# A change to a kernel

A Trainium2 kernel in raw Bass. Each change is traced through the code before it is run; then its result is given, and at the end why.

## The inputs

From the reference program:

~~~python
D_MODEL = 1024
BATCH = 1
SEQ = 256
DEPTH = 1
CHUNK = 64
HEAD_DIM = 64
N_HEADS_SB = 4
N_HEADS_CH = 8
CONV_CH = 256
CONV_WIDTH = 3
N_PREV_CHUNKS = 8
BAND = (N_PREV_CHUNKS + 1) * CHUNK
REL_CLIP = 128
Q_BLOCK = 128
D_SB = N_HEADS_SB * HEAD_DIM
D_CH = N_HEADS_CH * HEAD_DIM
D_MIX = D_SB + D_CH + CONV_CH
D_IN = 3 * D_SB + 3 * D_CH + 3 * CONV_CH
N_OUT_GROUPS = D_MIX // HEAD_DIM
D_FF = ((8 * D_MODEL // 3 + 255) // 256) * 256
EPS = 1e-6
GMLP_WIDTH = 768
GMLP_GROUPS = 4
GMLP_GROUP_DIM = GMLP_WIDTH // GMLP_GROUPS
GMLP_CHUNK = 128
HEADS_PER_GROUP = 4
DILATED_GROUPS = ((128, 1), (512, 4), (2048, 16))
N_ATTN_GROUPS = 3
N_ATTN_HEADS = N_ATTN_GROUPS * HEADS_PER_GROUP
ATTN_WIDTH = N_ATTN_HEADS * HEAD_DIM
ATTN_OUT_WIDTH = HEADS_PER_GROUP * HEAD_DIM
ATTN_BLOCK = 128
ROPE_THETA = 500000.0
ROT_DIM = HEAD_DIM // 4
N_BRANCHES = 2
IN_WIDTH = 2 * GMLP_WIDTH + 3 * ATTN_WIDTH + N_BRANCHES * D_MODEL
D_FF_2 = 2816
_drawn_inputs = setup_inputs
def setup_inputs(seed=0):
    out = dict(first_inputs(seed))
    for name, value in second_inputs(seed + 1).items():
        if name != "x":
            out[name + "_2"] = value
    return out
def setup_inputs(seed=0):
    import zlib
    import numpy as np
    out = dict(_drawn_inputs(seed))
    spreads = {}
    factors = {'q_norm_w': 4.219,
     'k_norm_w': 5.337,
     'out_norm_w': 3.388,
     'ffn_norm_w': 4.665,
     'mix_norm_g_2': 7.198,
     'gmlp_norm_g_2': 27.676,
     'ffn_norm_g_2': 16.537,
     'conv_b_2': 47.222,
     'final_norm_g_2': 8.111,
     'b_spatial_2': 3.419}
    for name, (base, spread) in spreads.items():
        noise = np.random.default_rng([zlib.crc32(name.encode()), seed]).standard_normal(out[name].shape)
        drawn = base * np.exp(spread * noise) if base else spread * noise
        out[name] = __import__('jax').numpy.asarray(drawn.astype(out[name].dtype))
    for name, factor in factors.items():
        out[name] = (out[name] * factor).astype(out[name].dtype)
    return out
~~~

## The kernel

This version passes the check below. Parts that the changes do not touch are left out, as marked.

~~~python
from contextlib import ExitStack
import numpy as np
import concourse.bass as bass
from concourse import mybir
F32 = mybir.dt.float32
F32R = mybir.dt.float32r
I32 = mybir.dt.int32
ALU = mybir.AluOpType
ACT = mybir.ActivationFunctionType
AX = mybir.AxisListType
P = 128
T = 256
TT = T // P
# ... lines 14 to 29 left out
GMLP = 768
GG = 4
GD = GMLP // GG
NG = 3
DILATION = (1, 4, 16)
HG = 4
# ... lines 36 to 60 left out
U_OUT2 = U_WA + GMLP // P // 2
# ... lines 62 to 70 left out
for _name, _n in (("out_norm", KT), ("ffn_norm", KT), ("mix_norm", KT), ("ffn_norm2", KT),
                  ("gmlp_norm", GMLP // P), ("q_norm", 1), ("k_norm", 1), ("conv1", 6),
# ... lines 73 to 80 left out
PT_BLOCKS = 2 * NG * 3
# ... lines 82 to 108 left out
for _r in range(HG // 2):
    for _i in range(PT_BANKS):
        PLAN[2 + _i].append(("pt2", _r, _i))
    PLAN[7].append(("o2", _r))
# ... lines 113 to 131 left out
def use(bank, what):
    return PLAN[bank].index(what)
# ... lines 134 to 144 left out
def full_count(bank, what):
    uses = [w for w in PLAN[bank] if (bank, w) not in END_UNIT]
    return uses.index(what) + 1
# ... lines 148 to 162 left out
def build(nc, A, out):
    with ExitStack() as ctx:
        def sb(name, shape, dt=F32, scope=ctx):
            return scope.enter_context(nc.sbuf_tensor(name, shape, dt))
# ... lines 167 to 185 left out
        after = sb("after", [P, P], F32R)
# ... lines 187 to 201 left out
        Z = sb("Z", [P, H_SB, 3 * P], scope=s1)
        E = sb("E", [P, H_SB, 3 * P], scope=s1)
        S1 = sb("S1", [P, 2, 3 * P], scope=s1)
        PT1 = sb("PT1", [P, 2, 3 * P], scope=s1)
        Y = sb("Y", [P, TT, D_SB + D_CH + D_CV], scope=s1)
        hc = sb("hc", [P, 2, T + 2], scope=s1)
        Eh = sb("Eh", [P, H_SB, 3 * P], F32R, scope=s1)
        El = sb("El", [P, H_SB, 3 * P], F32R, scope=s1)
        pairs = sb("pairs", [P, P], F32R, scope=s1)
        s1.close()
        sg = ExitStack()
        sb("before_G", [P, LEAD], scope=sg)
        G = sb("G", [P, FF_K, 2, T], F32R, scope=sg)
        sg.close()
        sp_ = ExitStack()
        PT2 = sb("PT2", [P, PT_BLOCKS * P], scope=sp_)
        rtmp = sb("rtmp", [P, 4, TT * 2 * HG * 8], scope=sp_)
        sp_.close()
        s2 = ExitStack()
        sb("before_gates", [P, LEAD], scope=s2)
        gates = sb("gates", [P, 2, KT, T], scope=s2)
        sx = ExitStack()
        sb("before_mx", [P, 8], scope=sx)
        mx = sb("mx", [P, KT, 2, T], F32R, scope=sx)
        mh, ml = mx[:, :, 0, :], mx[:, :, 1, :]
        sx.close()
        qk2 = sb("qk2", [P, TT, WIDE], scope=s2)
        v2 = sb("v2", [P, TT, ATT], scope=s2)
        vg = sb("vg", [P, TT, GMLP], scope=s2)
        qT2 = sb("qT2", [P, NG, 2, T], scope=s2)
        kT2 = sb("kT2", [P, NG, 2, T], scope=s2)
        ga = sb("ga", [P, 2, T], scope=s2)
        ua = sb("ua", [P, 2, T], scope=s2)
        us = sb("us", [P, 2, T], scope=s2)
        ac = sb("ac", [P, 2, T + 2], scope=s2)
        wsp = sb("wsp", [P, GG, P], scope=s2)
        bsp = sb("bsp", [P, GMLP // P, P], scope=s2)
        sm = ExitStack()
        mi = sb("mi", [P, 3 * P], I32, scope=sm)
        mj = sb("mj", [P, 3 * P], I32, scope=sm)
        sm.close()
        sa = ExitStack()
        S2 = sb("S2", [P, HG, NG, 3 * P], scope=sa)
        mask2 = sb("mask2", [P, NG, 3 * P], scope=sa)
        sa.close()
        xt = sb("xt", [P, TT, D], scope=s2)
        final_gain = sb("final_gain", [P, D], scope=s2)
        s2.close()
        cv = sq[:, 0:2, :]
        g_in = sq[:, 2:4, :]
        rb2 = side[:, 0, :]
        sq_parts = (None, yx[:, 0, :, :], yx[:, 0, :, :], hx[:, 0, :, :])
        minus_f, after_f, pairs_f = E[:, 0, 0:P], E[:, 0, P:2 * P], E[:, 1, 0:P]
        ysq = yx[:, 0:2, :, :]
        uT = sq
        xg = sq[:].rearrange("p k t -> p (k t)").rearrange("p (t d) -> p t d", t=TT)
        psum = ctx.enter_context(nc.psum_tensor("psum", [P, 8, 512], F32))
        bank = [psum[:, b, :] for b in range(8)]
        piece_loaded = [sem(f"piece_loaded{q}") for q in range(len(PIECES))]
        first_hi, piece_hi, piece_lo = sem("first_hi"), sem("piece_hi"), sem("piece_lo")
        unit_loaded = [sem(f"unit_loaded{s}") for s in range(RING)]
        unit_hi, unit_lo, unit_used = sem("unit_hi"), sem("unit_lo"), sem("unit_used")
        psum_full = [sem(f"psum_full{b}") for b in range(8)]
        psum_free = [sem(f"psum_free{b}") for b in range(8)]
        x_loaded = [sem(f"x_loaded{c}") for c in range(len(X_CHUNKS))]
        cols_loaded, bias_loaded = sem("cols_loaded"), sem("bias_loaded")
        wsp_loaded, bsp_loaded, pos_loaded = sem("wsp_loaded"), sem("bsp_loaded"), sem("pos_loaded")
        wsp_masked = sem("wsp_masked")
        h_hi, h_lo = sem("h_hi"), sem("h_lo")
        squares, folded, r_ready = sem("squares"), sem("folded"), sem("r_ready")
        sq_hi, sq_lo = sem("sq_hi"), sem("sq_lo")
        consts, mask_iota, mask_mod, masks2_done = sem("consts"), sem("mask_iota"), sem("mask_mod"), sem("masks2_done")
        pool_order, act_order, dve_order = sem("pool_order"), sem("act_order"), sem("dve_order")
        side_ready, gate_side, up_side = sem("side_ready"), sem("gate_side"), sem("up_side")
        x_done, qk_sq = sem("x_done"), sem("qk_sq")
        stats_b, root_b, qk_normed = sem("stats_b"), sem("root_b"), sem("qk_normed")
        z_soft, z_sp, z_w = sem("z_soft"), sem("z_sp"), sem("z_w")
        signs, z_hi, z_lo = sem("signs"), sem("z_hi"), sem("z_lo")
        s1_max, s1_exp = sem("s1_max"), sem("s1_exp")
        pv_done = sem("pv_done")
        y_squared, y_sq, y_root = sem("y_squared"), sem("y_sq"), sem("y_root")
        ysq_hi, ysq_lo, y_gained, y_ready = sem("ysq_hi"), sem("ysq_lo"), sem("y_gained"), sem("y_ready")
        y_normed, y_hi, cv_tap = sem("y_normed"), sem("y_hi"), sem("cv_tap")
        gate_scaled, gate_tap, gate_in, gate_act = sem("gate_scaled"), sem("gate_tap"), sem("gate_in"), sem("gate_act")
        g_prod, g_hi, g_lo = sem("g_prod"), sem("g_hi"), sem("g_lo")
        rope_in, rope_ready, q2_ready = sem("rope_in"), sem("rope_ready"), sem("q2_ready")
        s2_max, s2_exp, p2_normed = sem("s2_max"), sem("s2_exp"), sem("p2_normed")
        gates_done = sem("gates_done")
        gv_sq, gv_root, gv_normed, gv_act = sem("gv_sq"), sem("gv_root"), sem("gv_normed"), sem("gv_act")
        gu_in, u_done = sem("gu_in"), sem("u_done")
        ya_ready, ya_hi, ya_lo, yb_hi = sem("ya_ready"), sem("ya_hi"), sem("ya_lo"), sem("yb_hi")
        merged, m_hi, m_lo = sem("merged"), sem("m_hi"), sem("m_lo")
        gain_loaded, final_sq, final_part = sem("gain_loaded"), sem("final_sq"), sem("final_part")
        final_root, final_r, rest_ready = sem("final_root"), sem("final_r"), sem("rest_ready")
        out_ready, stored = sem("out_ready"), sem("stored")
        block = ctx.enter_context(nc.Block())
        def bc(ap, axis, n):
            dims = [list(d) for d in ap.ap]
            return bass.AP(tensor=ap.tensor, offset=ap.offset, ap=dims[:axis] + [[0, n]] + dims[axis:])
        def col(name, j=0):
            if name == "attn_norm":
                return attn_gain[:, j:j + 1]
            return cols[:, COLS[name] + j:COLS[name] + j + 1]
        def full(eng, b, what):
            if (b, what) in END_UNIT:
                eng.wait_ge(unit_used, END_UNIT[b, what] + 1)
            else:
                eng.wait_ge(psum_full[b], full_count(b, what))
        def free(eng, b, what):
            if use(b, what):
                eng.wait_ge(psum_free[b], use(b, what))
        def freed(eng, b, what):
            eng.wait_ge(psum_free[b], use(b, what) + 1)
# ... lines 315 to 317 left out
        def side_of_job(name, j):
            return KT + 2 * F2.index(name) + j
# ... lines 320 to 328 left out
        def pv_read(eng, h):
            if h % 4 == 3:
                full(eng, PVB[h // 4], ("pvb", h // 4))
# ... lines 332 to 406 left out
        def _(act):
# ... lines 408 to 412 left out
            def split(u):
# ... lines 414 to 419 left out
                act.copy(whi[s][:], raw[s][:]).then_inc(unit_hi, 1)
            def split_piece(q):
                u, a, b = PIECES[q]
                act.wait_ge(unit_loaded[u % RING] if b == UNIT else piece_loaded[q], 16)
                act.copy(whi[u % RING][:, a:b], raw[u % RING][:, a:b]).then_inc(unit_hi if b == UNIT else piece_hi, 1)
# ... lines 425 to 430 left out
            def root(n):
                b = STATS_BANK[n]
                full(act, b, ("stats", n))
                act.activation(rb[:], bank[b][:, 0:T], ACT.Sqrt, bias=EPS, scale=(-1.0 if n else 1.0) / D)\
                   .then_inc(psum_free[b], 1)
            def squares_high(n):
                act.wait_ge(folded, n + 1)
                act.copy(sq_parts[n][:, 0, :], sq[:, 0, :]).then_inc(sq_hi, 1)
            def evac_tokens(blk, name, t, dst):
                b = job_banks(blk, name)[t]
                full(act, b, (("in1", "in2")[blk - 1], name))
                act.activation(dst, bank[b][:], ACT.Copy, scale=rcol[:, t:t + 1]).then_inc(psum_free[b], 1)
# ... lines 443 to 445 left out
            def side_half(name, j):
                b = BANKS2[name][j]
                full(act, b, ("in2", name))
                if name != F2[0]:
                    before = F2[F2.index(name) - 1]
                    freed(act, BANKS2[before][j], ("in2", before))
                act.copy(side[:, j, :], bank[b][:, T:2 * T]).then_inc(side_ready, 1)
            def side_tile(what, f):
                b = 4 + f % 4
                full(act, b, (what, f))
                act.copy(side[:, f % 2, :], bank[b][:, T:2 * T]).then_inc(side_ready, 1)
# ... lines 457 to 495 left out
            def b_evac_pt(h):
                full(act, 6 + h % 2, ("ptb", h))
                if h >= 2:
                    pv_read(act, h - 2)
                act.copy(PT1[:, h % 2, :], bank[6 + h % 2][:, 0:3 * P]).then_inc(psum_free[6 + h % 2], 1)
            def b_gains(j):
                for r in range(2):
                    b, tile = 2 + 2 * j + r, (qTb, kTb)[j]
                    full(act, b, (("tqb", r), ("tkb", r))[j])
                    act.activation(tile[:, 2 * r:2 * r + 2, :], bank[b][:], ACT.Copy,
                                   scale=(qgain[:], col("k_norm"))[j]).then_inc(psum_free[b], 1)
# ... lines 507 to 514 left out
            def y_square(i):
# ... lines 516 to 522 left out
                else:
                    full(act, 7, ("tcv", 0))
# ... lines 525 to 532 left out
            def y_high(i):
                full(act, TY[i], ("ty", i))
# ... lines 535 to 538 left out
            def stick_square():
                full(act, 5, ("pva", 0))
# ... lines 541 to 543 left out
                act.copy(ysq[:, 0, :, :], y_scr(3)).then_inc(ysq_hi, 1)
            def stick_root():
                full(act, 6, ("ysum", 0))
                act.activation(y_scr(3), bank[6][:].rearrange("p (j t) -> p j t", j=2), ACT.Sqrt, bias=EPS, scale=1.0 / HD)\
                   .then_inc(psum_free[6], 1)
            def stick_high():
                for j in range(2):
# ... lines 551 to 554 left out
                    act.copy(yh[:, j, :], y_scr(3)[:, j, :]).then_inc(y_hi, 1)
            def qkv_cols(name, t):
                c = ("qb", "kb", "vb").index(name) * D_CH
                return qkv_b[:, t, c:c + D_CH]
            for n in range(1, len(IN1)):
# ... lines 560 to 581 left out
                if n == 5:
                    split(7)
                    act.copy(minus[:], minus_f)
                    act.copy(pairs[:], pairs_f)
                    act.copy(after[:], after_f).then_inc(signs, 1)
# ... lines 587 to 609 left out
                if n == 9:
                    full(act, 0, ("in1", "va"))
                    for t in range(TT):
                        ins = act.activation(v_a[:, t, :], bank[0][:, t * UF:(t + 1) * UF], ACT.Copy, scale=rcol[:, t:t + 1])
                    ins.then_inc(psum_free[0], 1)
# ... lines 615 to 620 left out
                if n == 10:
# ... lines 622 to 625 left out
                    act.copy(Eh[:], E[:]).then_inc(z_hi, 1)
# ... lines 627 to 662 left out
            def ff_high(blk, i):
                act.wait_ge(g_prod, 1 + FF_STEPS * blk + i)
                act.copy(G[:, 2 * i:2 * i + 2, 0, :], ua[:]).then_inc(g_hi, 1)
            def ff(blk, U, n):
# ... lines 667 to 670 left out
                    for j in range(2):
                        c = 8 * i + 4 * j
                        ins = act.activation(ga[:, j, :], ac[:, j, 2:T + 2], ACT.Identity, bias=col("conv2", c + 3),
                                             scale=col("conv2", c + 2))
                    ins.then_inc(gate_tap, 1)
                for i in range(FF_STEPS):
                    split(U + 2 * i + 2)
                    if i == 0:
                        squares_high(n)
                    if i > 0:
                        gate_act_of(blk, i - 1)
                    full(act, 0, (gate, i))
                    act.copy(side[:], psum[:, 0:2, T:2 * T]).then_inc(gate_side, 1)
                    if i > 0:
                        ff_high(blk, i - 1)
                    split(U + 2 * i + 3)
                    if blk == 1 and i > 0:
                        newest_tap(i)
                    full(act, 2, (up, i))
                    act.copy(us[:], psum[:, 2:4, T:2 * T]).then_inc(up_side, 1)
                    if i == 0:
                        root(n)
                        if blk == 1:
                            newest_tap(0)
                    if (blk, i) == (0, 7):
                        act.wait_ge(rope_in, 2)
                        act.activation(rope[:, 4:6, :], rope[:, 2:4, :], ACT.Sin).then_inc(rope_ready, 1)
                    if blk == 1 and i == 0:
                        act.dma_start(final_gain[:], A["final_gain"]).then_inc(gain_loaded, 16)
                    if blk == 1 and 2 <= i < 6:
                        j = i - 2
                        full(act, 4 + j, ("xt", j))
                        act.copy(xt[:, j % 2, j // 2 * WIDE:(j // 2 + 1) * WIDE], bank[4 + j][:]).then_inc(psum_free[4 + j], 1)
                gate_act_of(blk, FF_STEPS - 1)
                ff_high(blk, FF_STEPS - 1)
            act.dma_start(wsp[:], A["wsp"]).then_inc(wsp_loaded, 16)
            act.dma_start(bsp[:], A["bsp"]).then_inc(bsp_loaded, 16)
            ff(0, U_FF1, 1)
            for u in range(U_DOWN1, U_IN2):
                split(u + 2)
                if u == U_IN2 - 1:
                    root_table()
                tiles_of(u, U_DOWN1, FF_K, "down1", 0, "mix_norm", hh)
            def u_gelu(j):
                act.wait_ge(gu_in, 3 + j)
                act.activation(uT[:, 2 * j:2 * j + 2, :], uT[:, 2 * j:2 * j + 2, :], ACT.Gelu).then_inc(u_done, 1)
            def exp2(h):
                if h == 0:
                    act.wait_ge(s2_max, 1)
                for t in range(TT):
                    c = slice(0, P) if t == 0 else slice(P, 3 * P)
                    ins = act.activation(S2[:, h, :, c], S2[:, h, :, c], ACT.Exp, bias=small[:, 64 + 2 * h + t:65 + 2 * h + t],
                                         accum_out=small[:, 80 + 2 * h + t:81 + 2 * h + t])
                ins.then_inc(s2_exp, 1)
            def evac_pt2(r):
                if r:
                    full(act, 7, ("o2", 0))
                for i in range(PT_BANKS):
                    w = min(4 * P, (PT_BLOCKS - 4 * i) * P)
                    full(act, 2 + i, ("pt2", r, i))
                    act.copy(PT2[:, 4 * P * i:4 * P * i + w], bank[2 + i][:, 0:w]).then_inc(psum_free[2 + i], 1)
            def yb_high(r):
                full(act, 7, ("o2", r))
# ... lines 734 to 741 stand in the diff
                    root(2)
                split(u + 2)
                if n == 1:
                    act.wait_ge(r_ready, 2)
                if n in (3, 5, 7):
                    g = (n - 3) // 2
                    full(act, 2, ("tq", g))
                    act.activation(qT2[:, g, :, :], bank[2][:], ACT.Copy, scale=HD ** -0.5).then_inc(psum_free[2], 1)
                    full(act, 3, ("tk", g))
                    act.copy(kT2[:, g, :, :], bank[3][:]).then_inc(psum_free[3], 1)
                if n in (8, 9):
                    exp2(2 * n - 16)
                    exp2(2 * n - 15)
                if n in (10, 11):
                    evac_pt2(n - 10)
                if n == 15:
                    act.wait_ge(gv_sq, 1)
                    act.activation(small[:, 2:4], small[:, 0:2], ACT.Sqrt, bias=EPS, scale=1.0 / GMLP).then_inc(gv_root, 1)
                if kind == "f":
                    side_half(name, 0)
                    if n in (17, 21):
                        j = 1 if n == 17 else 0
                        act.wait_ge(gu_in, 1 if n == 17 else 2)
                        act.activation(gates[:, j, :, :], gates[:, j, :, :], ACT.Sigmoid).then_inc(gates_done, 1)
                    if n == 22:
                        u_gelu(0)
                        u_gelu(1)
                    side_half(name, 1)
                if part == 1:
                    if name.startswith("qk"):
                        evac_pair(2, name, lambda t: qk2[:, t, :])
                    elif name == "v01":
                        evac_pair(2, name, lambda t: v2[:, t, 0:WIDE])
                    elif name == "vg":
                        for t in range(TT):
                            full(act, t, ("in2", name))
                            act.activation(v2[:, t, WIDE:ATT], bank[t][:, 0:UF], ACT.Copy, scale=rcol[:, t:t + 1])
                            act.activation(vg[:, t, 0:UF], bank[t][:, UF:WIDE], ACT.Copy, scale=rcol[:, t:t + 1])\
                               .then_inc(psum_free[t], 1)
                    elif name == "gv":
                        evac_pair(2, name, lambda t: vg[:, t, UF:GMLP])
                if n == 13:
                    act.activation(vg[:], vg[:], ACT.Gelu).then_inc(gv_act, 1)
            u_gelu(2)
            for j in range(3):
                act.wait_ge(ya_ready, j + 1)
                act.copy(yh[:, 2 * j:2 * j + 2, :], uT[:, 2 * j:2 * j + 2, :]).then_inc(ya_hi, 1)
            split(U_WA + 1)
            split(U_WA + 2)
            split(U_OUT2)
            for b in range(4):
# ... lines 793 to 795 left out
                for k in ((slice(2 * b, 2 * b + 2),) if b < 3 else (slice(6, 7), slice(7, 8))):
                    act.copy(mh[:, k, :], gates[:, 0, k, :]).then_inc(m_hi, 1)
# ... lines 798 to 844 left out
        def _(dve):
# ... lines 846 to 897 left out
            def out2_tile(f):
                b = 4 + f % 4
                full(dve, b, ("out2", f))
                dve.tensor_tensor(x[:, f, :], x[:, f, :], bank[b][:, 0:T], ALU.add).then_inc(psum_free[b], 1)
# ... lines 902 to 904 left out
            def tiles_of(u, U, k, what, squares0, gain, n, hi, lo):
                for f in ends_in(u, U, k):
                    b = 4 + f % 4
                    dve.wait_ge(side_ready, f + 1)
                    dve.tensor_tensor(side[:, f % 2, :], bank[b][:, 0:T], side[:, f % 2, :], ALU.add)\
                       .then_inc(psum_free[b], 1)
# ... lines 911 to 932 left out
            def evac_two(name, dst):
                what, banks = ("in2", name), BANKS2[name]
                for j in range(2):
                    dve.wait_ge(side_ready, side_of_job(name, j) + 1)
                    dve.tensor_tensor(dst[:, j, :], bank[banks[j]][:, 0:T], side[:, j, :], ALU.add)\
                       .then_inc(psum_free[banks[j]], 1)
# ... lines 939 to 964 left out
            def evac_one(name, dst, scale, rows):
                b = BANKS1[name][0]
                full(dve, b, ("in1", name))
                dve.scalar_tensor_tensor(dst, bank[b][:].rearrange("p (j t) -> p j t", j=2), scale, bc(rows, 1, 2),
                                         ALU.mult, ALU.mult).then_inc(psum_free[b], 1)
            def b_max(h):
                full(dve, 4 + h % 2, ("sb", h))
                if h >= 2:
                    full(dve, 6 + h % 2, ("ptb", h - 2))
# ... lines 974 to 979 left out
                ins.then_inc(psum_free[4 + h % 2], 1)
# ... lines 981 to 983 left out
            def heads_out(q):
                b = PVB[q]
                full(dve, b, ("pvb", q))
# ... lines 987 to 989 left out
                dve.tensor_tensor(Y[:, :, c:c + 4 * HD].rearrange("p t (h d) -> p h t d", d=HD),
                                  bank[b][:].rearrange("p (h t d) -> p h t d", h=4, t=TT),
                                  bc(r.rearrange("p (h t) -> p h t", t=TT), 3, HD), ALU.mult)\
                   .then_inc(psum_free[b], 1)
# ... lines 994 to 1021 left out
            def y_norm(i):
# ... lines 1023 to 1034 left out
                else:
                    dve.tensor_tensor(part, bank[7][:].rearrange("p (t h d) -> p t h d", t=TT, d=HD), rows, ALU.mult)\
                       .then_inc(psum_free[7], 1)
            def y_low(i):
# ... lines 1039 to 1043 left out
                ins.then_inc(psum_free[TY[i]], 1)
# ... lines 1045 to 1050 left out
            def stick_gain(j):
                dve.scalar_tensor_tensor(y_scr(3)[:, j, :], bank[5][:, j * T:(j + 1) * T], col("out_norm", j),
                                         y_scr(3)[:, j, :], ALU.mult, ALU.mult).then_inc(psum_free[5] if j else y_gained, 1)
# ... lines 1054 to 1063 left out
            def log_weights(i):
                full(dve, AA[i], ("aa", i))
                z = Z[:, 2 * i:2 * i + 2, 0:T] if i < 2 else Z[:, :, T:T + P]
                dve.tensor_tensor(z, z, bank[AA[i]][:].rearrange("p (h q) -> p h q", h=(2, 2, 4)[i]), ALU.add)\
                   .then_inc(psum_free[AA[i]], 1)
            split(3)
            for n in range(1, len(IN1)):
# ... lines 1071 to 1090 left out
                if n == 8:
# ... lines 1092 to 1095 left out
                    for h in range(H_SB):
                        full(dve, ZA[h], ("za", h))
                        dve.tensor_tensor(Z[:, h, :], bank[ZA[h]][:, 0:3 * P], mask_sb[:], ALU.add)\
                           .then_inc(psum_free[ZA[h]], 1)
# ... lines 1100 to 1116 left out
                if n == 11:
                    full(dve, 0, ("in1", "xc"))
                    freed(dve, 1, ("in1", "gc"))
                    dve.tensor_tensor(hc[:, :, 2:T + 2], g_in, bank[0][:].rearrange("p (j t) -> p j t", j=2), ALU.mult)\
                       .then_inc(psum_free[0], 1)
# ... lines 1122 to 1130 left out
            full(dve, 7, ("in1", "gb"))
            dve.tensor_tensor(cv, cv, bank[7][:].rearrange("p (j t) -> p j t", j=2), ALU.mult).then_inc(psum_free[7], 1)
# ... lines 1133 to 1146 left out
            for b in range(5):
                if b < 4:
                    full(dve, b, ("out1", b))
                    dve.tensor_tensor(x[:, 2 * b:2 * b + 2, :], x[:, 2 * b:2 * b + 2, :], bank[b][:], ALU.add)\
                       .then_inc(psum_free[b], 1)
# ... lines 1152 to 1165 left out
            def gate_sum(blk, i):
# ... lines 1167 to 1169 left out
                dve.tensor_tensor(ga[:], psum[:, 0:2, 0:T], side[:], ALU.add).then_inc(psum_free[0], 1)
# ... lines 1171 to 1185 left out
            def up_sum(blk, i):
# ... lines 1187 to 1189 left out
                dve.tensor_tensor(ua[:], psum[:, 2:4, 0:T], us[:], ALU.add).then_inc(psum_free[2], 1)
# ... lines 1191 to 1245 left out
            def max2(g):
                if g == 0:
                    dve.wait_ge(masks2_done, 1)
                for h in range(HG):
                    full(dve, 4 + h, ("s2", g, h))
                    for t in range(TT):
                        c, m = slice(0, P) if t == 0 else slice(P, 3 * P), 6 * h + 3 * t + g
                        ins = dve.tensor_tensor_reduce(S2[:, h, g, c], bank[4 + h][:, c], mask2[:, g, c], 1.0, -3e38,
                                                       ALU.add, ALU.max, small[:, m:m + 1])
                    ins.then_inc(psum_free[4 + h], 1)
                if g == NG - 1:
                    for h in range(HG):
                        freed(dve, 4 + h, ("s2", g, h))
                    dve.tensor_reduce(small[:, 64:64 + 2 * HG],
                                      small[:, 0:2 * HG * NG].rearrange("p (q g) -> p q g", g=NG), AX.X, ALU.max,
                                      negate=True).then_inc(s2_max, 1)
            def norm2(r):
                dve.wait_ge(s2_exp, 2 * r + 2)
                d = small[:, 80 + 4 * r:84 + 4 * r]
                done(dve.reciprocal(d, d))
                for h in (2 * r, 2 * r + 1):
                    for t in range(TT):
                        c = slice(0, P) if t == 0 else slice(P, 3 * P)
                        ins = dve.tensor_scalar(S2[:, h, :, c], S2[:, h, :, c], small[:, 80 + 2 * h + t:81 + 2 * h + t], None,
                                                ALU.mult)
                    ins.then_inc(p2_normed, 1)
            def yb_low(r):
                dve.wait_ge(yb_hi, r + 1)
                dve.tensor_tensor(yl[:, 6 + r, :], bank[7][:, r * T:(r + 1) * T], yh[:, 6 + r, :], ALU.subtract)\
                   .then_inc(psum_free[7], 1)
            mixed = qT2[:].rearrange("p g r t -> p (g r) t")
            def mix_out(b):
                full(dve, 4 + b, ("mix", b))
                for j in range(2):
                    f = 2 * b + j
                    ins = dve.scalar_tensor_tensor(mixed[:, f, :].rearrange("p (c t) -> p c t", c=TT),
                                                   bank[4 + b][:, j * T:(j + 1) * T].rearrange("p (c t) -> p c t", c=TT),
                                                   col("gmlp_norm", f), bc(bsp[:, f, :], 1, TT), ALU.mult, ALU.add)
                ins.then_inc(psum_free[4 + b], 1)
            def ya_product(j):
                freed(dve, 4 + j, ("mix", j))
                dve.wait_ge(u_done, j + 1)
                dve.tensor_tensor(uT[:, 2 * j:2 * j + 2, :], uT[:, 2 * j:2 * j + 2, :], mixed[:, 2 * j:2 * j + 2, :],
                                  ALU.mult).then_inc(ya_ready, 1)
            def gate_evac(j):
                ins = evac_two(f"gate{j}", gates[:, 1 if j < 4 else 0, 2 * (j % 4):2 * (j % 4) + 2, :])
                if j % 4 == 3:
                    ins.then_inc(gu_in, 1)
            def gu_evac(j):
                evac_two(f"gu{j}", uT[:, 2 * j:2 * j + 2, :]).then_inc(gu_in, 1)
            for n in range(len(IN2)):
                if n in (2, 4, 6):
# ... lines 1298 to 1305 stand in the diff
                    gu_evac(n - 21)
                if n in (5, 7, 8):
                    max2((5, 7, 8).index(n))
                if n in (9, 10):
                    norm2(n - 9)
                if n == 0:
                    squares_low(2)
                if n == 1:
                    rms(2, tokens=True)
                split(U_IN2 + n + 2)
                if n == 1:
                    dve.wait_ge(rope_ready, 1)
                if n == 14:
                    dve.wait_ge(gv_act, 1)
                    s_scr = S2[:, 0, :, :].rearrange("p g c -> p (g c)")[:, 0:GMLP]
                    done(dve.tensor_tensor_reduce(s_scr, vg[:, 0, :], vg[:, 0, :], 1.0, 0.0, ALU.mult, ALU.add,
                                                  small[:, 0:1]))
                    dve.tensor_tensor_reduce(s_scr, vg[:, 1, :], vg[:, 1, :], 1.0, 0.0, ALU.mult, ALU.add,
                                             small[:, 1:2]).then_inc(gv_sq, 1)
                if n == 15:
                    dve.wait_ge(gv_root, 1)
                    done(dve.reciprocal(small[:, 2:4], small[:, 2:4]))
                    for t in range(TT):
                        dve.tensor_scalar(vg[:, t, :], vg[:, t, :], small[:, 2 + t:3 + t], None, ALU.mult)\
                           .then_inc(gv_normed, 1)
                if n == 18:
                    dve.wait_ge(bsp_loaded, 16)
                    for b in range(3):
                        mix_out(b)
                if n == 22:
                    ya_product(0)
            gu_evac(2)
            ya_product(1)
            ya_product(2)
            for b in range(3):
                dve.wait_ge(ya_hi, b + 1)
                dve.tensor_tensor(yl[:, 2 * b:2 * b + 2, :], uT[:, 2 * b:2 * b + 2, :], yh[:, 2 * b:2 * b + 2, :],
                                  ALU.subtract).then_inc(ya_lo, 1)
            split(U_WA + 1)
            split(U_WA + 2)
            dve.wait_ge(gates_done, 1)
            for i, b in enumerate(WB_BANKS):
                full(dve, b, ("wb", i))
                dve.tensor_tensor(gates[:, 1, 2 * i:2 * i + 2, :], gates[:, 1, 2 * i:2 * i + 2, :], bank[b][:],
                                  ALU.mult).then_inc(psum_free[b], 1)
                freed(dve, b, ("wb", i))
            def merge(b):
                g0 = gates[:, 0, 2 * b:2 * b + 2, :]
                full(dve, 4 + b, ("wa", b))
                dve.tensor_tensor(g0, g0, bank[4 + b][:], ALU.mult).then_inc(psum_free[4 + b], 1)
                freed(dve, 4 + b, ("wa", b))
                dve.tensor_tensor(g0, g0, gates[:, 1, 2 * b:2 * b + 2, :], ALU.add).then_inc(merged, 1)
            def merged_low(b):
                for i, k in enumerate((slice(2 * b, 2 * b + 2),) if b < 3 else (slice(6, 7), slice(7, 8))):
                    dve.wait_ge(m_hi, b + i + 1)
                    dve.tensor_tensor(ml[:, k, :], gates[:, 0, k, :], mh[:, k, :], ALU.subtract).then_inc(m_lo, 1)
            dve.wait_ge(gates_done, 2)
            merge(0)
            split(U_OUT2)
            merge(1)
            merged_low(0)
            merge(2)
            merged_low(1)
            merged_low(2)
            split(U_OUT2 + 1)
            merge(3)
            merged_low(3)
            for u in range(U_OUT2, U_FF2 - 2):
                f = 2 * (u - U_OUT2)
                if f:
# ... lines 1376 to 1398 left out
            def final_add(j):
                t, c = j % 2, slice(j // 2 * WIDE, (j // 2 + 1) * WIDE)
                full(dve, 4 + j, ("down2", j))
                freed(dve, 4 + j, ("xt", j))
                dve.scalar_tensor_tensor(xt[:, t, c], bank[4 + j][:], rcol[:, t:t + 1], xt[:, t, c], ALU.mult, ALU.add)\
                   .then_inc(psum_free[4 + j], 1)
# ... lines 1405 to 1430 left out
            for b, a, w in ((1, 0, CUT), (0, CUT, WIDE - CUT)):
                full(dve, b, ("rest2", b))
                freed(dve, 7, ("down2", 3))
                rest = xt[:, 1, WIDE + a:WIDE + a + w]
                dve.scalar_tensor_tensor(rest, bank[b][:, 0:w], rcol[:, 1:2], rest, ALU.mult, ALU.add)\
                   .then_inc(psum_free[b], 1)
# ... lines 1437 to 1443 left out
        def _(pe):
# ... lines 1445 to 1568 left out
            def narrow_units(U, banks, what, n_k, src, arrived=None):
                for at in range(KT * n_k):
                    f, k = at // n_k, at % n_k
                    u, s = U + at // 16, (U + at // 16) % RING
                    if at % 16 == 0:
# ... lines 1574 to 1579 left out
                    w = slice(at % 16 * P, (at % 16 + 1) * P)
# ... lines 1581 to 1583 left out
                    if at % 16 == 15:
# ... lines 1585 to 1587 left out
            def wide_units(U, what, n_k, src, arrived):
                for at in range(KT * n_k):
                    f, k = at // n_k, at % n_k
                    u, s = U + at // 16, (U + at // 16) % RING
                    if at % 16 == 0:
# ... lines 1593 to 1598 left out
                    w = slice(at % 16 * P, (at % 16 + 1) * P)
                    ins = tiles(b, (whi[s][:, w], wlo[s][:, w]), src(k), k == 0, k == n_k - 1)
                    if at % 16 == 15:
# ... lines 1602 to 1796 left out
            def ff(blk, U, n, src):
                gate, up = ("gate1", "gate2")[blk], ("up1", "up2")[blk]
                before = (lambda j: freed(pe, j, ("out1", j)),
                          lambda j: freed(pe, j, ("wb", WB_BANKS.index(j))))[blk]
# ... lines 1801 to 1832 left out
                            ins = product(bank[4 + 2 * half + t][:], u, i, t, k == 0, k == FF_K - 1)
                            if i == 3 and t == 1:
                                ins.then_inc(unit_used, 1)
                            elif k == FF_K - 1:
                                ins.then_inc(psum_full[4 + 2 * half + t], 1)
                for t in range(TT):
                    for u in (N_UNITS - 2, N_UNITS - 1):
                        if t == 0:
                            ready(u)
                        if (t, u) == (1, N_UNITS - 1):
                            break
                        for i in range(4):
                            ins = product(bank[6 + t][:], u, i, t, False, i == 3 and u == N_UNITS - 1 - t)
                    ins.then_inc(unit_used if t else psum_full[6], 1)
                for b in range(2):
                    free(pe, b, ("rest2", b))
                for i in range(4):
                    ins = product(bank[1][:, 0:CUT], N_UNITS - 1, i, 1, i == 0, i == 3, 0, CUT)
                ins.then_inc(psum_full[1], 1)
                for i in range(4):
                    ins = product(bank[0][:, 0:WIDE - CUT], N_UNITS - 1, i, 1, i == 0, i == 3, CUT, WIDE)
                ins.then_inc(unit_used, 1)
            ff(0, U_FF1, 1, hx)
            wide_units(U_DOWN1, "down1", FF_K, lambda k: G[:, k, :, :], lambda k: pe.wait_ge(g_lo, 1 + k // 2))
            def turn_p2(r):
                pe.wait_ge(p2_normed, 2 * r + 2)
                for i in range(PT_BLOCKS):
                    b, h, g, j = 2 + i // 4, 2 * r + i // 9, i % 9 // 3, i % 3
                    if i % 4 == 0:
                        free(pe, b, ("pt2", r, i // 4))
                    ins = transpose(bank[b][:, i % 4 * P:(i % 4 + 1) * P], S2[:, h, g, j * P:(j + 1) * P])
                    if i % 4 == 3 or i == PT_BLOCKS - 1:
                        ins.then_inc(psum_full[b], 1)
            def scores2(g):
                freed(pe, 2, ("tq", g))
                freed(pe, 3, ("tk", g))
                for r in range(HG // 2):
                    for t in range(TT):
                        for h in (2 * r, 2 * r + 1):
                            rows, b = slice(HD * (h % 2), HD * (h % 2) + HD), 4 + h
                            if t == 0:
                                free(pe, b, ("s2", g, h))
                                pe.matmul(bank[b][:, 0:P], qT2[rows, g, r, 0:P], kT2[rows, g, r, 0:P], start=True, stop=True)
                            else:
                                pe.matmul(bank[b][:, P:3 * P], qT2[rows, g, r, P:T], kT2[rows, g, r, :], start=True,
                                          stop=True).then_inc(psum_full[b], 1)
            def values2(r):
                for i in range(PT_BANKS):
                    freed(pe, 2 + i, ("pt2", r, i))
                free(pe, 7, ("o2", r))
                for g in range(NG):
                    for s in range(TT):
                        for i in range(2):
                            h, rows, at = 2 * r + i, slice(HD * i, HD * (i + 1)), (9 * i + 3 * g + 2 * s) * P
                            ins = pe.matmul(bank[7][rows, r * T + s * P:(r + 1) * T], v2[:, s, g * UF + h * HD:g * UF + (h + 1) * HD],
                                            PT2[:, at:at + (TT - s) * P], start=g == 0 and s == 0,
                                            stop=g == NG - 1 and s == 1, skip_group_check=True)
                ins.then_inc(psum_full[7], 1)
            for n, (name, kind, part) in enumerate(IN2):
                if kind == "p":
                    pair_unit(U_IN2 + n, 2, name, part, norm=2 if n < 2 else None)
                elif kind == "f":
                    first, last = job_unit(U_IN2 + n, name)
                    first.then_inc(psum_full[BANKS2[name][0]], 1)
                    last.then_inc(unit_used, 1)
                else:
                    narrow_unit(U_IN2 + n, 2, name)
                if n == 0:
                    stats(2)
                if n in (2, 4, 6):
                    g = n // 2 - 1
                    pe.wait_ge(q2_ready, g + 1)
                    for m, what in ((0, ("tq", g)), (1, ("tk", g))):
                        free(pe, 2 + m, what)
                        for r in range(2):
                            for t in range(TT):
                                ins = transpose(bank[2 + m][:, r * T + t * P:r * T + (t + 1) * P],
                                                qk2[:, t, m * UF + r * P:m * UF + (r + 1) * P])
                        ins.then_inc(psum_full[2 + m], 1)
                if n in (4, 6, 7):
                    scores2((4, 6, 7).index(n))
                if n == 10:
# ... lines 1915 to 1923 stand in the diff
                        b2 = 4 + f // 2
                        if f % 2 == 0:
                            free(pe, b2, ("mix", f // 2))
                        for c in range(TT):
                            at = f * P
                            while at < (f + 1) * P:
                                g = at // GD
                                end = min((g + 1) * GD, (f + 1) * P)
                                lo_ = at - f * P
                                ins = pe.matmul(bank[b2][lo_:lo_ + end - at, (f % 2) * T + c * P:(f % 2) * T + (c + 1) * P],
                                                vg[:, c, at:end], wsp[:, g, :], start=True, stop=True)
                                at = end
                        if f % 2:
                            ins.then_inc(psum_full[b2], 1)
            freed(pe, 7, ("o2", 1))
            narrow_units(U_WB, WB_BANKS, "wb", 2, lambda k: yx[:, 6 + k, :, :])
            narrow_units(U_WA, (4, 5, 6, 7), "wa", GMLP // P, lambda k: yx[:, k, :, :], lambda k: pe.wait_ge(ya_lo, k // 2 + 1))
            out2_units()
            ff(1, U_FF2, 3, yx)
            down2_units()
def f_unit(w, j):
    return w[:, j * UF:(j + 1) * UF].reshape(KT, P, UF).transpose(1, 0, 2).reshape(P, UNIT)
def k_unit(w, m):
    return w[m * 2 * P:(m + 1) * 2 * P].reshape(2, P, D).transpose(1, 0, 2).reshape(P, UNIT)
def pair_units(w, blocks):
    wide = np.concatenate([w[:, j * UF:(j + 1) * UF] for j in blocks], axis=1)
    return [half.reshape(KT // 2, P, WIDE).transpose(1, 0, 2).reshape(P, UNIT) for half in (wide[:D // 2], wide[D // 2:])]
def in_units(w, jobs):
    units = []
    for _, kind, blocks in jobs:
        units += pair_units(w, blocks) if kind == "p" else [f_unit(w, j) for j in blocks]
    return units
def tile_units(w):
    n = w.shape[0] // P
    flat = w.reshape(n, P, KT, P).transpose(1, 2, 0, 3).reshape(P, n * KT * P)
    return [flat[:, u * UNIT:(u + 1) * UNIT] for u in range(n * KT // 16)]
def token_units(w):
    n = w.shape[0] // P
    flat = w.reshape(n, P, D // WIDE, WIDE).transpose(1, 2, 0, 3).reshape(P, n * D)
    return [flat[:, u * UNIT:(u + 1) * UNIT] for u in range(n * D // UNIT)]
def ff_units(gate, up):
    units = []
    for i in range(FF_STEPS):
        units += [f_unit(gate, i), f_unit(up, i)]
    return units
def as_cols(v):
    return v.reshape(-1, P).T
def kernel(**inputs):
    import concourse.bacc as bacc
    from concourse.bass_utils import run_bass_kernel_spmd
    a = {k: np.asarray(v) for k, v in inputs.items()}
    x = a["x"][0]
# ... lines 1976 to 1995 left out
    bsp = np.repeat(a["b_spatial_2"][0], GD, axis=0).reshape(GMLP // P, P, P).transpose(1, 0, 2)
# ... lines 1997 to 2016 left out
~~~

## The check

Each version is built for the chip and then run in the instruction-level simulator with its race detector on. The run must end, and the outputs must be finite and agree with the reference within bounds. A version can fail by a data race, a semaphore race, a deadlock, NaN or inf, wrong values, a read of memory that it has not written, or a refusal by the build. The simulator fills memory that was never written with NaN and refuses most reads of bytes that still belong to an earlier tile. The race detector takes semaphore waits and drains, with what follows from them, as order. Queue order serves between TensorE's matmuls and transposes, except in the row-tile case below; on another engine it does not order a compute instruction's write after an earlier compute instruction's read, whatever the distance. It also counts as data races, when nothing orders them, two engines on one PSUM bank and 32-partition quadrant, reads included; two matmuls from different row tiles of one tiling mode into one bank and quadrant; and two Pool instructions in which different Q7 cores both read or both write the same 16 partitions, the cores being counted from each operand's start partition. A wait on an engine's compute instruction covers its earlier compute instructions. Most reads of SBUF or PSUM bytes last written under another tensor's name are refused, padding included.

## Change 1, to the kernel above

~~~diff
--- before.py
+++ after.py
@@ -734,8 +734,8 @@
                 act.copy(yh[:, 6 + r, :], bank[7][:, r * T:(r + 1) * T]).then_inc(yb_hi, 1)
             for n, (name, kind, part) in enumerate(IN2):
                 u = U_IN2 + n
-                if n in (11, 12):
-                    yb_high(n - 11)
+                if n in (11, 18):
+                    yb_high((11, 18).index(n))
                 if n == 0:
                     squares_high(2)
                 if n == 1:
@@ -1298,8 +1298,8 @@
                     for b in range(2):
                         freed(dve, b, ("in2", f"qk{n // 2 - 1}"))
                     rope_heads(n // 2 - 1)
-                if n in (11, 12):
-                    yb_low(n - 11)
+                if n in (11, 18):
+                    yb_low((11, 18).index(n))
                 if 13 <= n < 21:
                     gate_evac(n - 13)
                 if n > 20:
@@ -1915,9 +1915,8 @@
                     values2(0)
                 if n in (9, 10):
                     turn_p2(n - 9)
-                if n == 11:
+                if n == 17:
                     values2(1)
-                if n == 17:
                     pe.wait_ge(gv_normed, TT)
                     pe.wait_ge(wsp_masked, 1)
                     for f in range(GMLP // P):
~~~

### Trace

1. Hunks in order.
 - ACT: `yb_high(1)` moves from n=12 to n=18 (reads bank 7, writes `yh[:, 7, :]`, increments `yb_hi`).
 - DVE: `yb_low(1)` moves from n=12 to n=18 (waits `yb_hi`, reads bank 7, writes `yl[:, 7, :]`, increments `psum_free[7]`).
 - PE: `values2(1)` moves from n=11 to the front of the n=17 block (reads `PT2` and `v2`, writes bank 7, increments `psum_full[7]`). The mix matmuls still follow it.

2. Indices. `(11, 18).index(n)` gives 0 and 1, so both helpers still run once each with r=0 and r=1. The second `yb_hi` increment meets `dve.wait_ge(yb_hi, r + 1)` at 2. No count changes.

3. Can the new places wait in a circle? PE at n=17 enters `values2(1)`.
 - It waits `freed(pe, 2 + i, ("pt2", 1, i))`, met by `evac_pt2(1)` on ACT at n=11.
 - It waits `free(pe, 7, ("o2", 1))`, met by `yb_low(0)` on DVE at n=11.
 - ACT at n=18 waits for that result, and DVE at n=18 waits for ACT.
 - PE unit 17 needs the splits of `U_IN2 + 17`, issued at n=15 by `split(u + 2)` and `split(U_IN2 + n + 2)`.
 No printed wait points backwards. The lines giving `BANKS2` are left out; a gate job on bank 7 could alter this, but none is printed.

4. Bank 7 itself. r=1 writes columns 256..511, after `yb_low(0)` has freed the bank. ACT reads after `psum_full[7]`; DVE reads after `yb_hi`. PE's `freed(pe, 7, ("o2", 1))` still stands before `wb` reads `yx[:, 6 + k]`. This handoff is ordered.

5. Other operands that now live longer. `v2` has no printed later write before the mix; `mx`, which overlays it, is written only at the merge. The n=14 scratch `s_scr` covers 768 of the 1152 floats of head 0 of `S2`. `turn_p2(0)` consumed that head before `values2(0)`, and DVE is behind that through `yb_low(0)`. Heads 2 and 3 are in `PT2` already.

6. Does `PT2` survive until n=17? `PT2` is allocated in `sp_`, which is closed before `s2` opens; `before_gates` and then `gates` start at the same base. Sizes per partition: `PT2` is 18·128·4 = 9216 bytes, at 0..9215. `gates` starts at 4·LEAD: half 0 spans 8192 bytes, half 1 the next 8192. The value of `LEAD` is left out. Overlap with half 0 exists whenever 4·LEAD is under 9216; with half 1 only under 1024.

7. Who writes `gates`? `if 13 <= n < 21: gate_evac(n - 13)` on DVE. j=0..3 (n=13..16) write half 1. j=4 at n=17 writes `gates[:, 0, 0:2, :]`, bytes 4·LEAD to 4·LEAD+2047. j=7 at n=20 is the last.
 Before the edit, DVE at n=12 waited in `yb_low(1)` for `yb_hi` 2, hence for ACT after `full(act, 7, ("o2", 1))`, hence for PE's last `PT2` read. Every gate write came behind it. Now that wait stands at n=18, behind `gate_evac(0)` to `gate_evac(4)`.

8. Does another wait order `gate_evac(4)` against the `PT2` read? It waits `side_ready` for gate4. The side copies depend on PE's gate4 matmuls, issued before n=17's `values2(1)`, so they do not cover that read. In the other direction, PE in `values2(1)` waits only on the pt2 frees and `o2` 0; any bank wait for the gate job at n=17 depends on `BANKS2`, which is not shown. The architecture page of the Trainium skill says engines run in parallel and synchronize only through semaphores, so DVE's write and PE's read have no printed order. From j=5 on, DVE is again behind `yb_low(1)`.

9. Is overlap likely? Placing `PT2` and `rtmp` (11264 bytes together) in their own closed scope under `gates` makes sense chiefly as reuse of `gates` space before it is live. A `LEAD` of 2304 floats or more would keep `PT2` clear; the printed lines neither show nor exclude that. If `LEAD` is under 256, the end of `PT2` also lies under half 1, written from n=13, and the read could be refused as another tensor's bytes.

10. Weighing. Counts, bank 7 and the wait graph hold as far as printed. The weak point is the removed order between the last `PT2` read and the first `gates` writes. The forecast is a data race between DVE's `gate_evac` writes (j=4 for most values of `LEAD`) and PE's `PT2` reads in `values2(1)`. A refused stale read is the nearest alternative, and a pass follows only if `LEAD` clears `PT2`.

Verdict before the run: it fails with a data race (chance of passing: 29 in 100).

### Result

The version failed with a data race.

~~~text
RaceCondition: Single-core race (core 0)
READ(PT2) without proper synchronization with prior op WRITE(gates) which is DVE instruction #453, but this READ is only synchronized with DVE instructions through #450.
Prior Instruction I-2217 : DVE TensorTensor wait:S[side_ready]>=17 out=[dt.float32@gates_set:[[4096, 128], [1, 256]]] in=[dt.float32@psum_set:[[4096, 128], [1, 256]], dt.float32@side_set:[[512, 128], [1, 256]]] op=AluOpType.add  update:S[psum_free0]++1
Current Instruction I-5477 :  PE Matmult wait:S[psum_free7]>=16 out=[dt.float32@psum_set+3840:[[4096, 64], [1, 256]]] in=[dt.float32@PT2_set:[[2304, 128], [1, 256]], dt.float32@v2_set+128:[[1536, 128], [1, 64]]] start_tensor_calc=True stop_tensor_calc=False tile_size=(128, 64) tile_position=(0, 0) 
~~~

## Trying a fix

Steps 7 and 8 found it: DVE #453, waiting `side_ready` 17, is `gate_evac(4)`; PE, covered through #450, reads `PT2` 0..255. Hence `LEAD` is under 256 and step 9's half 1 collides too. `PT2` needs space idle until n=17: `qT2` plus `kT2`, 3072 floats.

~~~diff
--- before.py
+++ after.py
@@ -215,5 +215,5 @@
         sg.close()
         sp_ = ExitStack()
-        PT2 = sb("PT2", [P, PT_BLOCKS * P], scope=sp_)
+        sb("before_rtmp", [P, PT_BLOCKS * P], scope=sp_)
         rtmp = sb("rtmp", [P, 4, TT * 2 * HG * 8], scope=sp_)
         sp_.close()
@@ -229,4 +229,7 @@
         v2 = sb("v2", [P, TT, ATT], scope=s2)
         vg = sb("vg", [P, TT, GMLP], scope=s2)
+        s_pt2 = ExitStack()
+        PT2 = sb("PT2", [P, PT_BLOCKS * P], scope=s_pt2)
+        s_pt2.close()
         qT2 = sb("qT2", [P, NG, 2, T], scope=s2)
         kT2 = sb("kT2", [P, NG, 2, T], scope=s2)
~~~

`PT2` no longer meets `gates`. `scores2(2)` precedes the transposes awaited by `evac_pt2`, and `mix_out` waits for matmuls issued after `values2(1)`, so both ends of the reuse are ordered. The 2304 floats fit inside the later 3072, and the pad leaves `rtmp` in place, so the space total stays. Counts are unchanged. Left-out users of these bytes or of bank 7 are the remaining risk; a pass is likely. Chance of passing: 86 in 100.

The patched version passed the check.

The run confirms that `PT2` can lie under `qT2` and `kT2` with the moved calls kept; it was not run on a chip. The patch cures the fault at both `gates` halves and adds no wait: the transposes and the mix matmuls already ordered the reuse. It gives up no part of the change. The pad `before_rtmp` was not tested alone, so its need is not proven.

## Why change 1 failed

The deciding rule is the check's: engines are ordered by semaphore waits and what follows from them, and none ordered DVE's `gate_evac(4)` against PE's `PT2` reads in `values2(1)`, in either direction. Before change 1, `yb_low(1)` at n=12 waited through `yb_hi` and `full(act, 7, ("o2", r))` for the last of those reads, ahead of `gate_evac(0)`.

A chip could give wrong values: the architecture page says engines synchronize only through semaphores, so PE can read gate sums as probabilities. A chip was not run.

The trace in hindsight. Steps 6 to 8 decided it: the shared space, the moved `yb_low(1)` wait, and no order left between `gate_evac(4)` and `values2(1)`.

Steps 6, 8 and 9 rested on the unprinted `LEAD` and `BANKS2`. The message settles the overlap and shows bank 0 for this job. With `LEAD` under 256, step 9's second case also holds: `gate_evac(0)` overwrites the tail of `PT2` before `values2(1)` reads it. The check stopped before it, so a wait ahead of `gate_evac(4)` alone would have left wrong data.

To carry over. When a consumer moves later in a kernel whose buffers share space, list the writers of the overlaying tensor and check whether the wait that moved along was what held them back.
